# A change to a kernel

A Trainium2 kernel in Tile for eight cores. Each change is traced through the code before it is run; then its result is given, and at the end why.

## The inputs

From the reference program:

~~~python
D_MODEL = 2048
BATCH = 1
SEQ = 256
DEPTH = 1
CHUNK = 64
D_BRANCH = D_MODEL // 2
HEAD_DIM = 64
RWKV_HEADS = D_BRANCH // HEAD_DIM
ATTN_HEADS = D_BRANCH // HEAD_DIM
LORA_DECAY = 64
LORA_ICLR = 64
DECAY_SCALE = 0.606531
PAST_CHUNKS = 8
PAST = PAST_CHUNKS * CHUNK
BAND = (PAST_CHUNKS + 1) * CHUNK
REL_CLIP = 256
N_BRANCH = 2
NORM_EPS = 1e-6
GN_EPS = 64e-5
IN_SIZES = (D_BRANCH,) * 8 + (D_MODEL,) * 2
D_IN = sum(IN_SIZES)
kernel_name = "hybrid_rwkv7_chunkattn_gated_block"
_first_inputs = setup_float32
_narrow_inputs = setup_float32
~~~

The reference program's inputs, by name, type and shape, before any split over the cores:

~~~text
x: bfloat16 [1, 256, 2048]
pre_norm_g: bfloat16 [1, 2048]
post_norm_g: bfloat16 [1, 2048]
w_in: bfloat16 [1, 2048, 12288]
mu_rkv: bfloat16 [1, 3, 1024]
mu_wa: bfloat16 [1, 2, 2048]
w0: bfloat16 [1, 1024]
w1: bfloat16 [1, 2048, 64]
w2: bfloat16 [1, 64, 1024]
a0: bfloat16 [1, 1024]
a1: bfloat16 [1, 2048, 64]
a2: bfloat16 [1, 64, 1024]
k_k: bfloat16 [1, 1024]
k_a: bfloat16 [1, 1024]
r_k: bfloat16 [1, 16, 64]
ln_x_g: bfloat16 [1, 1024]
ln_x_b: bfloat16 [1, 1024]
rel_bias: bfloat16 [1, 16, 513]
w_branch_rwkv: bfloat16 [1, 1024, 2048]
w_branch_attn: bfloat16 [1, 1024, 2048]
b_merge: bfloat16 [1, 2, 2048]
w_out: bfloat16 [1, 2048, 2048]
~~~

## The kernel

This version passes the check below. Lines that stand in the diff are not repeated here, as marked.

~~~python
from concourse import mybir
import concourse.bass as bass
BF = mybir.dt.bfloat16
F = mybir.dt.float32
A = mybir.AluOpType
AF = mybir.ActivationFunctionType
X = mybir.AxisListType.X
GROUPS = [list(range(8))]
DECAY = 0.606531
def input_shard_spec():
    a = ("core_a", "core_b", "hbm")
    return {
        "mu_rkv": (None, None, a),
        "w0": (None, a), "a0": (None, a), "k_k": (None, a), "k_a": (None, a),
        "ln_x_g": (None, a), "ln_x_b": (None, a),
        "w2": (None, None, a), "a2": (None, None, a),
        "r_k": (None, a, None), "rel_bias": (None, a, None),
        "w_branch_rwkv": (None, None, a), "w_branch_attn": (None, None, a),
        "b_merge": (None, None, a), "w_out": (None, None, a),
        "post_norm_g": (None, a),
# ... lines 21 to 27 stand in the diff
    out = outs[0]
    TAGS = {"w_r": "wr", "evr": "wr", "w_k": "wk", "eva": "wk",
            "w_mr": "wmr", "evm0": "wmr", "w_ma": "wma", "evm1": "wma", "w_qa": "wqa", "evo0": "wqa", "w_ka": "wka", "evo1": "wka"}
    def T(shape, dt, name):
        return sb.tile(shape, dt, name=name, tag=TAGS.get(name, name))
    BUFS = {"c": 2, "pj": 2, "at": 2, "inv": 2}
    def PS(tag, dt=F):
        return pp.tile([128, 512 if dt == F else 1024], dt, name=tag, tag=tag, bufs=BUFS[tag])
    def mm(o, l, r, start=True, stop=True, **k):
        PE.matmul(o, l, r, start=start, stop=stop, **k)
    gm = T([12, 512], BF, "gm")
    nc.scalar.dma_start(out=gm[0:4, :], in_=ins["pre_norm_g"][0].rearrange("(q c) -> q c", q=4))
    nc.scalar.dma_start(out=gm[4:12, :], in_=ins["mu_wa"][0].rearrange("b (q c) -> (b q) c", q=4))
    xv = ins["x"][0].rearrange("(t p) d -> p t d", p=128)
    xq = [T([128, 2, 512], BF, f"x{q}") for q in range(4)]
    w1a1 = T([128, 2, 16, 64], BF, "w1a1")
    def load_x(q):
        nc.sync.dma_start(out=xq[q][:], in_=xv[:, :, 512 * q:512 * q + 512])
    load_x(0)
    for b, n in enumerate(("w1", "a1")):
        nc.sync.dma_start(out=w1a1[:, b].rearrange("p (q i) c -> p q i c", q=4),
                          in_=ins[n][0].rearrange("(q p i) c -> p q i c", q=4, p=128))
    for q in (1, 2, 3):
        load_x(q)
    pid = nc.sync.partition_id()
    rows = T([32, 128], BF, "rows")
    w2a2 = T([128, 128], BF, "w2a2")
    tiny = [(w2a2[0:64, :], ins["w2"][0]), (w2a2[64:128, :], ins["a2"][0]), (rows[0:3, :], ins["mu_rkv"][0])]
    late = []
    for i, n in enumerate(["w0", "a0", "k_k", "k_a", "ln_x_g", "ln_x_b"]):
        (tiny if i < 2 else late).append((rows[3 + i:4 + i, :], ins[n][:, :]))
    late.append((rows[9:10, :], ins["r_k"].rearrange("o h n -> o (h n)")))
    late.append((rows[10:14, :], ins["b_merge"][0].rearrange("b (t p) -> (b t) p", p=128)))
    def load_tiny(n):
        for _ in range(n):
            o, i = tiny.pop(0)
            nc.sync.dma_start(out=o, in_=i)
    wv = ins["w_in"][0].rearrange("(q p i) c -> p q i c", q=4, p=128)
    wg = {}
    def load_w(name, j):
        wg[name] = T([128, 16, 128], BF, "w_" + name)
        for q in range(4):
            nc.sync.dma_start(out=wg[name][:, 4 * q:4 * q + 4], in_=wv[:, q, :, bass.ds(pid * 128 + j * 1024, 128)])
            if tiny:
                load_tiny(1)
    load_w("k", 1)
    load_w("v", 2)
    load_w("r", 0)
    load_w("qa", 4)
    load_w("ka", 5)
    wb = {}
    def load_m(n, j):
        wg[n] = T([128, 16, 256], BF, "w_" + n)
        for q in range(4):
            nc.sync.dma_start(out=wg[n][:, 4 * q:4 * q + 4], in_=wv[:, q, :, bass.ds(pid * 256 + 8192 + j * 2048, 256)])
    def load_b(n, key):
        wb[n] = T([128, 8, 256], BF, "wb_" + n)
        nc.sync.dma_start(out=wb[n][:], in_=ins[key][0].rearrange("(r p) c -> p r c", p=128))
    load_m("ma", 1)
    bw = T([128, 2, 384], BF, "bw")
    rb = ins["rel_bias"]
    for h in range(2):
        rbv = rb[0, h:h + 1, 1:2]
        nc.sync.dma_start(out=bw[:, h, :], in_=bass.AP(rbv.tensor, rbv.offset, [[1, 128], [1, 384]]))
    load_w("va", 6)
    load_w("zr", 3)
    load_w("za", 7)
    load_b("a", "w_branch_attn")
    load_m("mr", 0)
    load_b("r", "w_branch_rwkv")
    wo = T([128, 16, 256], BF, "wo")
    nc.sync.dma_start(out=wo[:], in_=ins["w_out"][0].rearrange("(k p) c -> p k c", p=128))
    gpb = T([128, 256], BF, "gpb")
    gpv = ins["post_norm_g"]
    nc.sync.dma_start(out=gpb[:], in_=gpv[0:1, :].to_broadcast([128, 256]))
    ones = T([128, 128], BF, "ones")
    ident = T([128, 128], BF, "ident")
    V.memset(ones[:], 1.0)
    P.affine_select(ident[:], ones[:], [[-1, 128]], A.is_equal, 0.0, base=0, channel_multiplier=1)
    for o, i in late:
        P.dma_start(out=o, in_=i)
    onesb = T([128, 512], BF, "onesb")
    V.memset(onesb[:], 1.0)
    onesf = T([128, 128], F, "onesf")
    V.memset(onesf[:], 1.0)
    identf = T([128, 128], F, "identf")
    V.tensor_copy(identf[:], ident[:])
    neghalf = T([128, 2], F, "neghalf")
    V.memset(neghalf[:], -0.5)
    bones = T([128, 128], BF, "bones")
    V.memset(bones[:], 0.0)
    V.memset(bones[0:64, 0:64], 1.0)
    V.memset(bones[64:128, 64:128], 1.0)
    hsel = T([128, 2], BF, "hsel")
    V.memset(hsel[:], 0.0)
    V.memset(hsel[0:64, 0:1], 1.0)
    V.memset(hsel[64:128, 1:2], 1.0)
    zeros = T([128, 128], BF, "zeros")
    V.memset(zeros[:], 0.0)
    cmat = T([128, 128], BF, "cmat")
    V.scalar_tensor_tensor(cmat[:], bones[:], -1.0 / 64, ident[:], A.mult, A.add)
    identc2 = T([128, 2, 64], BF, "identc2")
    for i in range(2):
# ... lines 131 to 136 stand in the diff
    hT = T([128, 16, 256], BF, "hT")
    g32 = T([128, 4, 4], F, "g32")
    muwa = T([128, 2, 4, 4], BF, "muwa")
    ssq = T([128, 2, 4], F, "ssq")
    junk = T([128, 512], BF, "junk")
    junka = T([128, 512], BF, "junka")
    wd = T([128, 2, 16, 64], BF, "wd")
    lba = T([128, 257], F, "lba")
    V.memset(lba[:, 0:1], 0.0)
    E = mybir.EngineType
    warm = T([128, 2], BF, "warm")
    S.activation(warm[:], ones[:, 0:2], AF.Tanh)
    with tc.manual_schedule(engines={E.PE, E.Activation, E.DVE}):
        wps = PS("pj")
        for _ in range(6):
            mm(wps[:, 0:512], ones[:], onesb[:])
        gps = PS("c", BF)
        gpv = gps[:, 0:48].rearrange("p (i n) -> p i n", i=4)
        for i in range(4):
            PE.transpose(gpv[:, i, :], gm[0:12, i::4], ident[0:12, 0:12])
        V.tensor_copy(g32[:], gpv[:, :, 0:4].rearrange("p i q -> p q i"))
        V.tensor_copy(muwa[:], gpv[:, :, 4:12].rearrange("p i (b q) -> p b q i", b=2))
        mu16 = muwa[:].rearrange("p b q i -> p b (q i)")
        def turn(q):
            tp = PS("c" if q % 2 else "at", BF)
            tpv = tp[:].rearrange("p (k t) -> p k t", k=4)
            for i in range(4):
                for j in range(2):
                    PE.transpose(tpv[:, i, 128 * j:128 * j + 128], xq[q][:, j, i::4], ident[:])
            na = 4 if q == 0 else 2
            for i in range(na):
                S.activation(hT[:, 4 * q + i, :], tpv[:, i, :], AF.Copy, scale=g32[:, q, i:i + 1])
            return tpv[:, na:4], na
        def turn_v(q, rest):
            tpv, na = rest
            V.tensor_tensor(hT[:, 4 * q + na:4 * q + 4, :], tpv,
                            g32[:, q, na:4].unsqueeze(2).to_broadcast([128, 4 - na, 256]), A.mult)
        def stat(e, q):
            for j in range(2):
                xs_ = xq[q][:, j, :]
                if e is S:
                    S.activation(junka[:], xs_, AF.Square, accum_out=ssq[:, j, q:q + 1])
                else:
                    V.scalar_tensor_tensor(junk[:], xs_, 1.0, xs_, A.mult, A.mult, accum_out=ssq[:, j, q:q + 1])
        lp1, lp0 = PS("inv"), PS("inv")
        def lora(l, w, q):
            for k in range(4 * q, 4 * q + 4):
                for b in range(2):
                    mm(l[64 * b:64 * b + 64, 0:256], w[:, b, k, :], hT[:, k, :], start=(k == 0), stop=(k == 15))
        def warm_up(n):
            for _ in range(n):
                mm(wps[:, 0:512], ones[:], onesb[:])
        turn(0)
        warm_up(2)
        V.tensor_tensor(wd[:, 0], w1a1[:, 0], mu16[:, 0].unsqueeze(2).to_broadcast([128, 16, 64]), A.mult)
        P.tensor_tensor(wd[:, 1], w1a1[:, 1], mu16[:, 1].unsqueeze(2).to_broadcast([128, 16, 64]), A.mult)
        r1 = turn(1)
        turn_v(1, r1)
        warm_up(1)
        lora(lp0, w1a1, 0)
        r2 = turn(2)
        turn_v(2, r2)
        lora(lp0, w1a1, 1)
        r3 = turn(3)
        turn_v(3, r3)
        for q in (2, 3):
            lora(lp0, w1a1, q)
        for q in range(4):
            lora(lp1, wd, q)
        for q in (0, 1):
            stat(V, q)
        for q in (2, 3):
            stat(S, q)
        vps = PS("at", BF)
        PE.transpose(vps[:, 0:14], rows[0:14, :], ident[0:14, 0:14])
        vec = T([128, 14], F, "vec")
        V.tensor_copy(vec[:], vps[:, 0:14])
        MU = lambda i: vec[:, i:i + 1]
        KK, KA, LG, LB = vec[:, 5:6], vec[:, 6:7], vec[:, 7:8], vec[:, 8:9]
        vec2 = T([128, 10], F, "vec2")
        V.tensor_scalar(vec2[:, 0:3], vec[:, 0:3], -1.0, 1.0, A.mult, A.add)
        V.tensor_scalar(vec2[:, 3:5], vec[:, 3:5], 0.5, None, A.mult)
        V.tensor_scalar(vec2[:, 5:6], KA, 0.5, None, A.mult)
        V.tensor_scalar(vec2[:, 6:7], KA, -0.5, 1.0, A.mult, A.add)
        bmh = T([128, 4], F, "bmh")
        V.tensor_scalar(bmh[:], vec[:, 10:14], 0.5, None, A.mult)
        rkones = T([128, 128], BF, "rkones")
        V.tensor_scalar(rkones[:], bones[:], vec[:, 9:10], None, A.mult)
        rstd = T([128, 2], F, "rstd")
        V.tensor_reduce(rstd[:], ssq[:], X, A.add)
        V.tensor_scalar(rstd[:], rstd[:], 1.0 / 2048, 1e-6, A.mult, A.add)
        P.tensor_tensor(rstd[:], rstd[:], neghalf[:], A.pow)
# ... lines 229 to 256 stand in the diff
    V.tensor_tensor(lt[:], lt[:], lba[:, 0:256], A.add)
    V.tensor_tensor(lt[:], lt[:], lba[:, 1:257], A.subtract)
# ... lines 259 to 264 stand in the diff
    tw = T([128, 256], F, "tw")
# ... lines 266 to 271 stand in the diff
    L5 = T([128, 4, 65], F, "L5")
    fl = lambda t: t.rearrange("p c t -> p (c t)")
    V.tensor_tensor_scan(fl(L5[:]), fl(rst[:]), fl(lw[:]), 0.0, A.mult, A.add)
    c4 = lambda t: t.rearrange("p (c t) -> p c t", t=64)
    eP, eI, eV = (T([128, 256], BF, n) for n in ("eP", "eI", "eV"))
# ... lines 277 to 319 stand in the diff
                    cs = slice(128 * j + 64 * f, 128 * j + 64 * f + 64)
# ... lines 321 to 349 stand in the diff
            for f in range(2):
                mm(ps[HF[f], 64 * h:64 * h + 64], TT1[HF[f], j, h, :], identc2[HF[f], 0, :])
        t1 = T([128, 2, 64], BF, f"T1_{j}")
        evac(j, t1[:], ps[:, 0:128].rearrange("p (h t) -> p h t", h=2))
# ... lines 354 to 368 stand in the diff
                for f in range(2):
                    mm(tps[HF[f], 128 + 64 * h:192 + 64 * h], xs[j][HF[f], h, :], TTc[j][HF[f], h, :])
            if not last:
                for h in range(2):
                    for f in range(2):
                        mm(tps[HF[f], 64 * h:64 * h + 64], TTc[j][HF[f], h, :], xs[j][HF[f], h, :])
            tt = T([128, 2, 2, 64], BF, f"TTn{b}_{j}")
            if last:
                evac(j, tt[:, 1], tps[:, 128:256].rearrange("p (h t) -> p h t", h=2))
# ... lines 378 to 479 stand in the diff
                o = yp[HF[f], HF[h]]
                mm(o, LrkT[HF[f], j, h, :], Vn[j][HF[f], HF[h]], start=False, stop=False)
                mm(o, LrbT[HF[f], j, h, :], H[j][HF[f], h, :], start=False, stop=(j == 0 and f == 0 and h == 1))
        for f in range(2):
# ... lines 484 to 517 stand in the diff
            bt_ = T([128, n], BF, f"bias{h}{j}")
            hi = 255 + 128 * j
# ... lines 520 to 559 stand in the diff
        mm(op_[hs, 0:256], va[:, 0, hs], PT[:, h, 0, :], stop=False)
        mm(op_[hs, 128:256], va[:, 1, hs], PT[:, h, 1, 128:256], start=False)
    ya = T([128, 256], BF, "ya")
# ... lines 563 to 606 stand in the diff
        ps = PS("at")
        for q in range(16):
            mm(ps[:, 0:256], evm[:, q // 2, q % 2, :], wo[:, q, :], start=(q == 0), stop=(q == 15))
        jk = T([128, 256], BF, f"jk{j}")
        sc = T([128, 1], F, f"sc{j}")
        S.activation(jk[:], ps[:, 0:256], AF.Square, scale=0.5, accum_out=sc[:])
        V.scalar_tensor_tensor(om[:, 0:256], ps[:, 0:256], 0.5, gpb[:], A.mult, A.mult)
        V.tensor_copy(om[:, 256:257], sc[:])
        V.tensor_tensor(om[:, 257:258], sc[:], om[:, 256:257], A.subtract)
        evo = T([128, 8, 258], BF, f"evo{j}")
        _bcast(tc, evo, om[:], "R p c -> S p R c", f"o{j}")
        tot = T([128, 1], F, f"tot{j}")
        V.tensor_reduce(tot[:], evo[:, :, 256:258], mybir.AxisListType.XY, A.add)
        V.tensor_scalar(tot[:], tot[:], 1.0 / 2048, 1e-6, A.mult, A.add)
        P.tensor_tensor(tot[:], tot[:], neghalf[:, 0:1], A.pow)
        for q in range(4):
            res = T([128, 2, 256], BF, f"res{j}{q}")
            if q % 2 == 0:
                V.tensor_scalar(res[:], evo[:, 2 * q:2 * q + 2, 0:256], tot[:], None, A.mult)
            else:
                S.activation(res[:], evo[:, 2 * q:2 * q + 2, 0:256], AF.Copy, scale=tot[:])
# ... lines 628 to 643 stand in the diff
        inc = cc.remote_dma_broadcast_einops(dst[:], src, remote_sem=s, repeat=pat)
        cc.wait_inc(s, inc, acquire=[dst[:]])
~~~

## The check

Each version is built for the chip and then run in the instruction-level simulator with its race detector on. The run must end, and the outputs must be finite and agree with the reference within bounds. A version can fail by a data race, a semaphore race, a deadlock, NaN or inf, wrong values, a read of memory that it has not written, or a refusal by the build. The simulator fills memory that was never written with NaN and refuses most reads of bytes that still belong to an earlier tile. Tile gives a tile its slot at its first write; tiles of one tag take their slots in the order in which the code first writes them, while other ready work may be reordered; a deadlock over slots is found when the kernel is built.

## Change 1, to the kernel above

~~~diff
--- before.py
+++ after.py
@@ -21,7 +21,8 @@
     }
 def kernel(tc, ins, outs):
     with tc.sbuf_pool(name="sb", bufs=1) as sb, tc.psum_pool(name="ps", bufs=1) as pp:
-        _body(tc, ins, outs, sb, pp)
+        with tc.manual_schedule(engines={mybir.EngineType.PE}):
+            _body(tc, ins, outs, sb, pp)
 def _body(tc, ins, outs, sb, pp):
     nc = tc.nc
     V, S, P, PE = nc.vector, nc.scalar, nc.gpsimd, nc.tensor
@@ -131,6 +132,28 @@
         V.tensor_tensor(identc2[:, i], ident[:, 0:64], ident[:, 64:128], A.add)
     lev = [1, 2, 4, 8, 16, 32]
     lm = {}
+    I32 = mybir.dt.int32
+    ti, si, xi = (T([128, 64], I32, n) for n in ("ti", "si", "xi"))
+    P.iota(ti[:], [[1, 64]], base=0, channel_multiplier=0)
+    P.iota(si[:], [[0, 64]], base=0, channel_multiplier=1)
+    V.tensor_scalar(si[:], si[:], 63, None, A.bitwise_and)
+    V.tensor_tensor(xi[:], ti[:], si[:], A.bitwise_xor)
+    tf, sf, xf = (T([128, 64], F, n) for n in ("tf", "sf", "xf"))
+    for o_, i_ in ((tf, ti), (sf, si), (xf, xi)):
+        V.tensor_copy(o_[:], i_[:])
+    mskT = T([128, 2, 64], BF, "mskT")
+    V.tensor_tensor(mskT[:, 0, :], tf[:], sf[:], A.is_gt)
+    V.tensor_tensor(mskT[:, 1, :], tf[:], sf[:], A.is_ge)
+    cb = {}
+    for b in lev:
+        cb[b] = T([128, 64], BF, f"cb{b}")
+        V.scalar_tensor_tensor(cb[b][:], xf[:], float(b), mskT[:, 0, :], A.is_ge, A.mult)
+    for b in lev:
+        if b == 32:
+            lm[b] = cb[b]
+        else:
+            lm[b] = T([128, 64], BF, f"lm{b}")
+            V.tensor_tensor(lm[b][:], cb[b][:], cb[2 * b][:], A.subtract)
     rst = T([128, 4, 65], F, "rst")
     V.memset(rst[:], 1.0)
     V.memset(rst[:, :, 0:1], 0.0)
@@ -229,28 +252,46 @@
         dg = T([128, 2, 128], F, "dg")
         for j in range(2):
             V.tensor_scalar(dg[:, j, :], identf[:], rstd[:, j:j + 1], None, A.mult)
+    rbc = T([128, 256], F, "rbc")
+    def rbc_matmul():
         rps = PS("c")
         mm(rps[:, 0:256], onesf[:], dg[:].rearrange("p a b -> p (a b)"))
-        rbc = T([128, 256], F, "rbc")
         S.activation(rbc[:], rps[:, 0:256], AF.Copy)
-    mskT = T([128, 2, 64], BF, "mskT")
-    for i, op in ((0, A.is_gt), (1, A.is_ge)):
-        mf = T([128, 128], BF, f"mf{i}")
-        P.affine_select(mf[:], bones[:], [[1, 128]], op, 0.0, base=0, channel_multiplier=-1)
-        P.tensor_tensor(mskT[:, i, :], mf[:, 0:64], mf[:, 64:128], A.add)
-    for b in lev:
-        m = T([128, 128], BF, f"lmf{b}")
-        nb = 64 // b
-        P.memset(m[:], 0.0)
-        P.memset(m[:].rearrange("p (n h b) -> p n h b", h=2, b=b)[:, :, 1, :], 1.0)
-        m3 = m[:].rearrange("p (n c) -> p n c", c=2 * b)
-        P.affine_select(m3, m3, [[-2 * b, nb], [0, 2 * b]], A.is_ge, 0.0, base=0, channel_multiplier=1)
-        P.affine_select(m3, m3, [[2 * b, nb], [0, 2 * b]], A.is_ge, 0.0, base=b - 1, channel_multiplier=-1)
-        lm[b] = T([128, 64], BF, f"lm{b}")
-        P.tensor_tensor(lm[b][:], m[:, 0:64], m[:, 64:128], A.add)
-    def proj(ps_ap, w, c0=0):
-        for k in range(16):
-            mm(ps_ap, w[:, k, c0:c0 + 128], hT[:, k, :], start=(k == 0), stop=(k == 15))
+    queue = []
+    def fill(n):
+        while n > 0 and queue:
+            try:
+                n -= next(queue[0])
+            except StopIteration:
+                queue.pop(0)
+    def drain():
+        fill(1 << 20)
+    def gproj(w, done, c0=0):
+        ps = PS("pj")
+        for k_ in range(16):
+            mm(ps[:, 0:256], w[:, k_, c0:c0 + 128], hT[:, k_, :], start=(k_ == 0), stop=(k_ == 15))
+            if k_ < 15:
+                yield 1
+        done(ps)
+        yield 1
+    raws, shf = {}, {}
+    for n in "kvr":
+        raws[n] = T([128, 257], F, "raw_" + n)
+        V.memset(raws[n][:, 0:1], 0.0)
+    def shifted(n):
+        idx = "rkv".index(n)
+        def done(ps):
+            raw = raws[n]
+            V.tensor_tensor(raw[:, 1:257], ps[:, 0:256], rbc[:], A.mult)
+            tmp = T([128, 256], F, "tmp_" + n)
+            S.activation(tmp[:], raw[:, 1:257], AF.Copy, scale=vec2[:, idx:idx + 1])
+            shf[n] = T([128, 256], BF, "t_" + n)
+            V.scalar_tensor_tensor(shf[n][:], raw[:, 0:256], MU(idx), tmp[:], A.mult, A.add)
+        return gproj(wg[n], done)
+    queue += [shifted("k")]
+    drain()
+    k = shf["k"]
+    rbc_matmul()
     lt = T([128, 256], F, "lt")
     V.tensor_tensor(lba[:, 1:257], lp1[:, 0:256], rbc[:], A.mult)
     V.tensor_tensor(lt[:], lp0[:, 0:256], rbc[:], A.mult)
@@ -259,6 +300,13 @@
     lsb = T([128, 256], BF, "lsb")
     S.activation(lsb[0:64, :], lt[0:64, :], AF.Tanh)
     S.activation(lsb[64:128, :], lt[64:128, :], AF.Copy)
+    sq = T([128, 256], BF, "sq")
+    S.activation(sq[:], k[:], AF.Square, scale=KK)
+    kkr, kf, k2, bb = (T([128, 256], BF, n) for n in ("kkr", "kf", "k2", "bb"))
+    V.tensor_scalar(kkr[:], k[:], KK, None, A.mult)
+    queue += [shifted("v")]
+    drain()
+    v = shf["v"]
     l2 = PS("c"), PS("c")
     mm(l2[0][:, 0:256], w2a2[0:64, :], lsb[0:64, :])
     mm(l2[1][:, 0:256], w2a2[64:128, :], lsb[64:128, :])
@@ -266,6 +314,12 @@
     ta = T([128, 256], BF, "ta")
     S.activation(tw[:], l2[0][:, 0:256], AF.Tanh, scale=0.5, bias=vec2[:, 3:4])
     S.activation(ta[:], l2[1][:, 0:256], AF.Tanh, scale=0.5, bias=vec2[:, 4:5])
+    sps = PS("at")
+    for j in range(2):
+        mm(sps[:, 2 * j:2 * j + 2], sq[:, 128 * j:128 * j + 128], hsel[:])
+    nn = T([128, 4], F, "nn")
+    V.tensor_scalar(nn[:], sps[:, 0:4], 1e-24, -2.0, A.max, A.mult)
+    V.reciprocal(nn[:], nn[:])
     lw = T([128, 4, 65], F, "lw")
     V.memset(lw[:, :, 0:1], 0.0)
     V.tensor_scalar(lw[:, :, 1:65], tw[:].rearrange("p (c t) -> p c t", t=64), -DECAY / 2, -DECAY / 2, A.mult, A.add)
@@ -277,43 +331,55 @@
     PC = T([128, 4], F, "PC")
     S.activation(c4(eI[:]), L5[:, :, 1:65], AF.Exp, scale=-1.0)
     S.activation(c4(eV[:]), L5[:, :, 0:64], AF.Exp)
-    S.activation(PC[:], L5[:, :, 64], AF.Exp)
-    S.activation(c4(eP[:]), L5[:, :, 1:65], AF.Exp)
-    def shifted(n):
-        idx = "rkv".index(n)
-        ps = PS("pj")
-        proj(ps[:, 0:256], wg[n])
-        raw = T([128, 257], F, "raw_" + n)
-        V.memset(raw[:, 0:1], 0.0)
-        V.tensor_tensor(raw[:, 1:257], ps[:, 0:256], rbc[:], A.mult)
-        tmp = T([128, 256], F, "tmp_" + n)
-        S.activation(tmp[:], raw[:, 1:257], AF.Copy, scale=vec2[:, idx:idx + 1])
-        t = T([128, 256], BF, "t_" + n)
-        V.scalar_tensor_tensor(t[:], raw[:, 0:256], MU(idx), tmp[:], A.mult, A.add)
-        return t
-    k = shifted("k")
-    sq = T([128, 256], BF, "sq")
-    S.activation(sq[:], k[:], AF.Square, scale=KK)
-    sps = PS("c")
-    for j in range(2):
-        mm(sps[:, 2 * j:2 * j + 2], sq[:, 128 * j:128 * j + 128], hsel[:])
-    nn = T([128, 4], F, "nn")
-    V.tensor_scalar(nn[:], sps[:, 0:4], 1e-24, -2.0, A.max, A.mult)
-    V.reciprocal(nn[:], nn[:])
-    kkr, kf, k2, bb = (T([128, 256], BF, n) for n in ("kkr", "kf", "k2", "bb"))
-    V.tensor_scalar(kkr[:], k[:], KK, None, A.mult)
     V.tensor_scalar(kf[:], ta[:], vec2[:, 5:6], vec2[:, 6:7], A.mult, A.add)
     V.scalar_tensor_tensor(bb[:], ta[:], 1.0, kkr[:], A.add, A.mult)
     AR = T([128, 2, 256], BF, "AR")
     bt, kt, be, ke, rk = (T([128, 256], BF, n) for n in ("bt", "kt", "be", "ke", "rk"))
+    V.tensor_tensor(bt[:], bb[:], eI[:], A.mult)
     V.tensor_tensor(AR[:, 0, :], kkr[:], eV[:], A.mult)
-    V.tensor_tensor(bt[:], bb[:], eI[:], A.mult)
+    queue += [shifted("r")]
+    drain()
+    r = shf["r"]
+    qT, kT = T([128, 256], BF, "qT"), T([128, 256], BF, "kT")
+    va = T([128, 2, 128], BF, "va")
+    def done_q(ps):
+        V.scalar_tensor_tensor(qT[:], ps[:, 0:256], 0.125, rbc[:], A.mult, A.mult)
+    def done_k(ps):
+        V.tensor_tensor(kT[:], ps[:, 0:256], rbc[:], A.mult)
+    def gva():
+        for j in range(2):
+            ps = PS("pj")
+            for kb in range(16):
+                mm(ps[:, 0:128], hT[:, kb, 128 * j:128 * j + 128], wg["va"][:, kb, :], start=(kb == 0), stop=(kb == 15))
+                if kb < 15:
+                    yield 0.5
+            S.activation(va[:, j, :], ps[:, 0:128], AF.Copy, scale=rstd[:, j:j + 1])
+            yield 0.5
+    sil = {}
+    def gsilu(n):
+        def done(ps):
+            zs = T([128, 256], F, "zs_" + n)
+            V.tensor_tensor(zs[:], ps[:, 0:256], rbc[:], A.mult)
+            th = T([128, 256], F, "th_" + n)
+            S.activation(th[:], zs[:], AF.Tanh, scale=0.5)
+            sil[n] = T([128, 256], F, "sl_" + n)
+            V.scalar_tensor_tensor(sil[n][:], th[:], 1.0, zs[:], A.add, A.mult)
+        return gproj(wg[n], done)
+    tg = {n: T([128, 2, 256], F, "tg" + n) for n in ("ma", "mr")}
+    def ggate(n, ct):
+        bi = 0 if n == "mr" else 1
+        def done(ps):
+            g = T([128, 256], F, f"g{n}{ct}")
+            V.tensor_tensor(g[:], ps[:, 0:256], rbc[:], A.mult)
+            S.activation(tg[n][:, ct], g[:], AF.Tanh, scale=0.5, bias=bmh[:, 2 * bi + ct:2 * bi + ct + 1])
+        return gproj(wg[n], done, 128 * ct)
+    queue += [gproj(wg["qa"], done_q), gproj(wg["ka"], done_k), ggate("ma", 0), ggate("ma", 1), gva(), gsilu("zr"), gsilu("za"),
+              ggate("mr", 0)]
     HF = [slice(0, 64), slice(64, 128)]
-    LabT = T([128, 2, 2, 64], BF, "LabT")
-    def prod(l, i):
+    def prod(l, i, tag="c"):
         pvs = []
         for h in range(2):
-            ps = PS("c")
+            ps = PS(tag)
             pv = ps[:, 0:128].rearrange("p (j t) -> p j t", j=2)
             for j in range(2):
                 for f in range(2):
@@ -321,29 +387,94 @@
                     mm(pv[HF[f], j, :], l[HF[h], cs], AR[HF[h], i, cs])
             pvs.append(pv)
         return pvs
+    def evac(j, o, i):
+        if j:
+            S.activation(o, i, AF.Copy)
+        else:
+            V.tensor_copy(o, i)
     pvs = prod(bt, 0)
+    LabT = T([128, 2, 2, 64], BF, "LabT")
     for j in range(2):
         for h in range(2):
             n1 = nn[:, 2 * j + h:2 * j + h + 1]
-            if h == 0:
+            if j:
                 S.activation(LabT[:, j, h, :], pvs[h][:, j, :], AF.Copy, scale=n1)
             else:
                 V.tensor_scalar(LabT[:, j, h, :], pvs[h][:, j, :], n1, None, A.mult)
     LT = {}
     lab4 = LabT[:].rearrange("p j h t -> p (j h) t")
+    TT1 = T([128, 2, 2, 64], BF, "TT1")
     for b in lev:
         LT[b] = T([128, 2, 2, 64], BF, f"LT{b}")
-        e = V if b in (1, 2, 4) else P
-        e.tensor_tensor(LT[b][:].rearrange("p j h t -> p (j h) t"), lab4, lm[b][:].unsqueeze(1).to_broadcast([128, 4, 64]), A.mult)
-    TT1 = T([128, 2, 2, 64], BF, "TT1")
-    V.tensor_tensor(TT1[:].rearrange("p j h t -> p j (h t)"), LT[1][:].rearrange("p j h t -> p j (h t)"),
-                    identc2[:].rearrange("p h t -> p (h t)").unsqueeze(1).to_broadcast([128, 2, 128]), A.add)
+        V.tensor_tensor(LT[b][:].rearrange("p j h t -> p (j h) t"), lab4, lm[b][:].unsqueeze(1).to_broadcast([128, 4, 64]), A.mult)
+        if b == 1:
+            V.tensor_tensor(TT1[:].rearrange("p j h t -> p j (h t)"), LT[1][:].rearrange("p j h t -> p j (h t)"),
+                            identc2[:].rearrange("p h t -> p (h t)").unsqueeze(1).to_broadcast([128, 2, 128]), A.add)
+    S.activation(PC[:], L5[:, :, 64], AF.Exp)
+    S.activation(c4(eP[:]), L5[:, :, 1:65], AF.Exp)
+    V.tensor_tensor(k2[:], k[:], kf[:], A.mult)
+    V.tensor_tensor(kt[:], k2[:], eI[:], A.mult)
+    V.tensor_tensor(AR[:, 1, :], r[:], eP[:], A.mult)
+    pcb = PC[:].unsqueeze(2).to_broadcast([128, 4, 64])
+    P.tensor_tensor(c4(be[:]), c4(bt[:]), pcb, A.mult)
+    P.tensor_tensor(c4(ke[:]), c4(kt[:]), pcb, A.mult)
+    dps = {}
+    for c in (1, 2):
+        dps[c] = T([128, 128], BF, f"dp{c}")
+        P.tensor_scalar(dps[c][:], ident[:], PC[:, c:c + 1], None, A.mult)
+    P.tensor_tensor(rk[:], r[:], k2[:], A.mult)
+    Wm, Bn, Kn, Vn = {}, {}, {}, {}
+    LakT, LrbT, LrkT = (T([128, 2, 2, 64], BF, n) for n in ("LakT", "LrbT", "LrkT"))
+    ms = lambda i: mskT[:, i, :].unsqueeze(1).to_broadcast([128, 2, 64])
+    def side_lak():
+        pvs = prod(kt, 0)
+        for h in range(2):
+            V.tensor_tensor(LakT[:, :, h, :], pvs[h], ms(0), A.mult)
+    def side_nat(j):
+        js = slice(128 * j, 128 * j + 128)
+        tp = PS("c")
+        mm(tp[:, 0:128], v[:, js], cmat[:])
+        mm(tp[:, 128:256], AR[:, 0, js], ident[:])
+        mm(tp[:, 256:384], ke[:, js], ident[:])
+        mm(tp[:, 384:512], be[:, js], ident[:])
+        W = T([128, 2, 128], BF, f"W{j}")
+        kv = T([128, 2, 128], BF, f"kvn{j}")
+        S.activation(kv[:, 1, :], tp[:, 0:128], AF.Copy)
+        S.activation(W[:, :, 0:64], tp[:, 128:256].rearrange("p (h d) -> p h d", h=2), AF.Copy)
+        V.tensor_copy(kv[:, 0, :], tp[:, 256:384])
+        bn = T([128, 2, 64], BF, f"bn{j}")
+        for h in range(2):
+            V.tensor_scalar(bn[:, h, :], tp[:, 384 + 64 * h:448 + 64 * h], nn[:, 2 * j + h:2 * j + h + 1], None, A.mult)
+        Kn[j], Vn[j] = kv[:, 0, :], kv[:, 1, :]
+        Bn[j] = bn[:].rearrange("p h d -> p (h d)")
+        Wm[j] = W
+    def side_lv():
+        for j in range(2):
+            lv = PS("c")
+            for h in range(2):
+                for f in range(2):
+                    mm(lv[HF[f], 64 * h:64 * h + 64], LakT[HF[f], j, h, :], Vn[j][HF[f], HF[h]])
+            evac(j, Wm[j][:, :, 64:128], lv[:, 0:128].rearrange("p (h d) -> p h d", h=2))
+    def side_lrb():
+        pvs = prod(bt, 1)
+        for j in range(2):
+            for h in range(2):
+                V.scalar_tensor_tensor(LrbT[:, j, h, :], pvs[h][:, j, :], nn[:, 2 * j + h:2 * j + h + 1], mskT[:, 1, :], A.mult, A.mult)
+    def side_lrk():
+        pvs = prod(kt, 1)
+        for h in range(2):
+            V.tensor_tensor(LrkT[:, :, h, :], pvs[h], ms(1), A.mult)
+    bv = T([128, 256], F, "bv")
+    def side_bonus():
+        bps = PS("at")
+        mm(bps[:, 0:256], rkones[:], rk[:])
+        V.tensor_tensor(bv[:], bps[:, 0:256], v[:], A.mult)
+    sides = [side_lak, lambda: side_nat(0), lambda: side_nat(1), side_lv, side_lrb, side_lrk, side_bonus]
+    def side():
+        if sides:
+            sides.pop(0)()
+    fill(7)
     Tc, TTc = {}, {}
-    def evac(j, o, i):
-        if j:
-            S.activation(o, i, AF.Copy)
-        else:
-            V.tensor_copy(o, i)
     for j in range(2):
         ps = PS("inv")
         for h in range(2):
@@ -354,15 +485,20 @@
         Tc[j], TTc[j] = t1[:], TT1[:, j]
     for b in lev[1:]:
         last = b == lev[-1]
-        xs = {}
+        xs, xp = {}, {}
         for j in range(2):
-            xps = PS("inv")
-            mm(xps[:, 0:128], ident[:], identc2[:].rearrange("p h t -> p (h t)"), stop=False)
+            xp[j] = PS("inv")
+            mm(xp[j][:, 0:128], ident[:], identc2[:].rearrange("p h t -> p (h t)"), stop=False)
+        fill(2)
+        for j in range(2):
             for h in range(2):
                 for f in range(2):
-                    mm(xps[HF[f], 64 * h:64 * h + 64], LT[b][HF[f], j, h, :], Tc[j][HF[f], h, :], start=False, stop=(h == 1))
+                    mm(xp[j][HF[f], 64 * h:64 * h + 64], LT[b][HF[f], j, h, :], Tc[j][HF[f], h, :], start=False, stop=(h == 1))
             xs[j] = T([128, 2, 64], BF, f"X{b}_{j}")
-            evac(j, xs[j][:], xps[:, 0:128].rearrange("p (h t) -> p h t", h=2))
+            evac(j, xs[j][:], xp[j][:, 0:128].rearrange("p (h t) -> p h t", h=2))
+        fill(3)
+        if b > 2:
+            side()
         for j in range(2):
             tps = PS("inv")
             for h in range(2):
@@ -378,102 +514,69 @@
             else:
                 evac(j, tt[:], tps[:, 0:256].rearrange("p (a h t) -> p a h t", a=2, h=2))
             Tc[j], TTc[j] = tt[:, 0], tt[:, 1]
-    v = shifted("v")
-    V.tensor_tensor(k2[:], k[:], kf[:], A.mult)
-    V.tensor_tensor(kt[:], k2[:], eI[:], A.mult)
-    pcb = PC[:].unsqueeze(2).to_broadcast([128, 4, 64])
-    P.tensor_tensor(c4(be[:]), c4(bt[:]), pcb, A.mult)
-    P.tensor_tensor(c4(ke[:]), c4(kt[:]), pcb, A.mult)
-    r = shifted("r")
-    V.tensor_tensor(AR[:, 1, :], r[:], eP[:], A.mult)
-    P.tensor_tensor(rk[:], r[:], k2[:], A.mult)
-    Wm, Bn, Kn, Vn = {}, {}, {}, {}
-    LakT = T([128, 2, 2, 64], BF, "LakT")
-    LrbT = T([128, 2, 2, 64], BF, "LrbT")
-    LrkT = T([128, 2, 2, 64], BF, "LrkT")
-    ms = lambda i: mskT[:, i, :].unsqueeze(1).to_broadcast([128, 2, 64])
-    pvs = prod(kt, 0)
-    for h in range(2):
-        V.tensor_tensor(LakT[:, :, h, :], pvs[h], ms(0), A.mult)
-    for j in range(2):
-        js = slice(128 * j, 128 * j + 128)
-        tp = PS("c")
-        mm(tp[:, 0:128], AR[:, 0, js], ident[:])
-        mm(tp[:, 128:256], be[:, js], ident[:])
-        mm(tp[:, 256:384], ke[:, js], ident[:])
-        mm(tp[:, 384:512], v[:, js], cmat[:])
-        W = T([128, 2, 128], BF, f"W{j}")
-        kv = T([128, 2, 128], BF, f"kvn{j}")
-        S.activation(kv[:], tp[:, 256:512].rearrange("p (a b) -> p a b", a=2), AF.Copy)
-        S.activation(W[:, :, 0:64], tp[:, 0:128].rearrange("p (h d) -> p h d", h=2), AF.Copy)
-        bn = T([128, 2, 64], BF, f"bn{j}")
-        for h in range(2):
-            S.activation(bn[:, h, :], tp[:, 128 + 64 * h:192 + 64 * h], AF.Copy, scale=nn[:, 2 * j + h:2 * j + h + 1])
-        Kn[j], Vn[j] = kv[:, 0, :], kv[:, 1, :]
-        Bn[j] = bn[:].rearrange("p h d -> p (h d)")
-        Wm[j] = W
-        lv = PS("c")
-        for h in range(2):
-            for f in range(2):
-                mm(lv[HF[f], 64 * h:64 * h + 64], LakT[HF[f], j, h, :], Vn[j][HF[f], HF[h]])
-        V.tensor_copy(W[:, :, 64:128], lv[:, 0:128].rearrange("p (h d) -> p h d", h=2))
-    pvs = prod(bt, 1)
-    for j in range(2):
-        for h in range(2):
-            V.scalar_tensor_tensor(LrbT[:, j, h, :], pvs[h][:, j, :], nn[:, 2 * j + h:2 * j + h + 1], mskT[:, 1, :], A.mult, A.mult)
-    pvs = prod(kt, 1)
-    for h in range(2):
-        V.tensor_tensor(LrkT[:, :, h, :], pvs[h], ms(1), A.mult)
+        fill(1)
+        if b > 2:
+            side()
+    fill(3)
     G, H, ZT = {}, {}, {}
     flat = lambda t: t.rearrange("p h d -> p (h d)")
-    dps = {}
-    for c in (1, 2):
-        dps[c] = T([128, 128], BF, f"dp{c}")
-        P.tensor_scalar(dps[c][:], ident[:], PC[:, c:c + 1], None, A.mult)
-    for j in range(2):
-        ps = PS("c")
+    for j in range(2):
+        ps = PS("inv")
         for h in range(2):
             for f in range(2):
                 mm(ps[HF[f], 128 * h:128 * h + 128], TTc[j][HF[f], h, :], Wm[j][HF[f], h, :])
         gh = T([128, 2, 2, 64], BF, f"GH{j}")
-        gv, pv = gh[:].rearrange("p a h d -> p h a d"), ps[:, 0:256].rearrange("p (h a d) -> p h a d", h=2, a=2)
-        if j:
-            S.activation(gv, pv, AF.Copy)
-        else:
-            V.tensor_copy(gv, pv)
+        evac(j, gh[:].rearrange("p a h d -> p h a d"), ps[:, 0:256].rearrange("p (h a d) -> p h a d", h=2, a=2))
         G[j], H[j] = gh[:, 0], gh[:, 1]
-    MT, St = {}, {}
-    for c in range(3):
+    while sides:
+        side()
+    fill(2)
+    MT, St, sps_ = {}, {}, {}
+    MTv = {}
+    def m_t(c):
         j, rs = c // 2, HF[c % 2]
+        ps = PS("inv")
+        mm(ps[:, 0:128], ident[:], dps[c][:], stop=False)
+        mm(ps[:, 0:128], flat(G[j][rs]), Bn[j][rs], start=False)
+        MT[c] = T([128, 128], BF, f"MT{c}")
+        V.tensor_tensor(MT[c][:], ps[:, 0:128], bones[:], A.mult)
+    def s_local(c):
+        j, rs = c // 2, HF[c % 2]
+        sps_[c] = PS("c")
+        mm(sps_[c][:, 0:128], Bn[j][rs], flat(H[j][rs]), stop=False)
+        mm(sps_[c][:, 0:128], Kn[j][rs], Vn[j][rs], start=False, stop=(c == 0))
+    def s_step(c):
         if c > 0:
-            ps = PS("c")
-            mm(ps[:, 0:128], ident[:], dps[c][:], stop=False)
-            mm(ps[:, 0:128], flat(G[j][rs]), Bn[j][rs], start=False)
-            m = T([128, 128], BF, f"MT{c}")
-            V.tensor_tensor(m[:], ps[:, 0:128], bones[:], A.mult)
-            MT[c] = m
-        ps = PS("c")
-        mm(ps[:, 0:128], Bn[j][rs], flat(H[j][rs]), stop=False)
-        mm(ps[:, 0:128], Kn[j][rs], Vn[j][rs], start=False, stop=(c == 0))
-        if c > 0:
-            mm(ps[:, 0:128], MT[c][:], St[c][:], start=False)
-        s = T([128, 128], BF, f"St{c + 1}")
-        V.tensor_tensor(s[:], ps[:, 0:128], bones[:], A.mult)
-        St[c + 1] = s
-    for j in range(2):
+            mm(sps_[c][:, 0:128], MT[c][:], St[c][:], start=False)
+        St[c + 1] = T([128, 128], BF, f"St{c + 1}")
+        V.tensor_tensor(St[c + 1][:], sps_[c][:, 0:128], bones[:], A.mult)
+    def z_t(j):
         z = T([128, 128], BF, f"ZT{j}")
         for f in range(2):
-            zp = PS("c")
+            zp = PS("inv")
             mm(zp[:, 0:64], ident[:], AR[:, 1, 128 * j + 64 * f:128 * j + 64 * f + 64], stop=False)
             for h in range(2):
-                mm(zp[HF[h], 0:64], G[j][HF[f], h, :], LrbT[HF[f], j, h, :], start=False)
+                mm(zp[HF[h], 0:64], G[j][HF[f], h, :], LrbT[HF[f], j, h, :], start=False, stop=True)
             S.activation(z[:, HF[f]], zp[:, 0:64], AF.Copy)
         ZT[j] = z
+    s_local(0)
+    s_step(0)
+    m_t(1)
+    s_local(1)
+    m_t(2)
+    fill(3)
+    s_step(1)
+    z_t(0)
+    s_local(2)
+    fill(3)
+    s_step(2)
+    z_t(1)
+    fill(2)
     yr = T([128, 256], BF, "yr")
-    epsg = {}
-    ynT = {}
+    yps = {}
     for j in range(2):
         yp = PS("c")
+        yps[j] = yp
         mm(yp[:, 0:128], zeros[:], ident[:], stop=False)
         for f in range(2):
             for h in range(2):
@@ -484,34 +587,21 @@
             c = 2 * j + f
             if c > 0:
                 mm(yp[HF[f], 0:128], ZT[j][:, HF[f]], St[c][:], start=False)
-        gss = T([128, 2], F, f"gss{j}")
-        ysq = T([128, 2, 64], BF, f"ysq{j}")
+    gss = T([128, 2, 2], F, "gss")
+    ysq = T([128, 2, 2, 64], BF, "ysq")
+    for j in range(2):
         for h in range(2):
-            S.activation(ysq[:, h, :], yp[:, HF[h]], AF.Square, scale=0.125, accum_out=gss[:, h:h + 1])
-        V.tensor_scalar(gss[:], gss[:], 64e-5, None, A.add)
-        P.tensor_tensor(gss[:], gss[:], neghalf[:], A.pow)
-        yn = T([128, 128], BF, f"yn{j}")
-        V.tensor_scalar(yn[:, 0:64], yp[:, 0:64], gss[:, 0:1], None, A.mult)
-        S.activation(yn[:, 64:128], yp[:, 64:128], AF.Copy, scale=gss[:, 1:2])
-        ytp = PS("c", BF)
-        PE.transpose(ytp[:, 0:128], yn[:], ident[:])
-        ynT[j] = ytp
-        if j == 0:
-            zr = _silu(nc, T, PS, proj, wg, rbc, "zr")
-            bps = PS("at")
-            mm(bps[:, 0:256], rkones[:], rk[:])
-            bv = T([128, 256], F, "bv")
-            V.tensor_tensor(bv[:], bps[:, 0:256], v[:], A.mult)
-            V.scalar_tensor_tensor(bv[:], bv[:], LB, zr[:], A.add, A.mult)
-            gs = T([128, 256], F, "gs")
-            V.tensor_scalar(gs[:], zr[:], LG, None, A.mult)
-        js = slice(128 * j, 128 * j + 128)
-        t1 = T([128, 128], F, f"t1{j}")
-        V.tensor_tensor(t1[:], ytp[:, 0:128], gs[:, js], A.mult)
-        V.tensor_tensor(yr[:, js], t1[:], bv[:, js], A.add)
-    evr = T([128, 8, 256], BF, "evr")
-    _bcast(tc, evr, yr[:], "R p t -> S p R t", "r")
-    bias = {}
+            S.activation(ysq[:, j, h, :], yps[j][:, HF[h]], AF.Square, scale=0.125, accum_out=gss[:, j, h:h + 1])
+    g4 = gss[:].rearrange("p j h -> p (j h)")
+    V.tensor_scalar(g4, g4, 64e-5, None, A.add)
+    P.tensor_tensor(g4, g4, neghalf[:, 0:1].to_broadcast([128, 4]), A.pow)
+    yns = {}
+    for j in range(2):
+        yns[j] = T([128, 128], BF, f"yn{j}")
+        V.tensor_scalar(yns[j][:, 0:64], yps[j][:, 0:64], gss[:, j, 0:1], None, A.mult)
+        S.activation(yns[j][:, 64:128], yps[j][:, 64:128], AF.Copy, scale=gss[:, j, 1:2])
+    PT = T([128, 2, 2, 256], BF, "PT")
+    bias, prb = {}, {}
     for h in range(2):
         for j in range(2):
             n = 128 * (j + 1)
@@ -520,40 +610,59 @@
             P.tensor_copy(bt_[:], bw[:, h, hi - n + 1:hi + 1][:, ::-1])
             P.memset(bt_[0:64, n - 64:n], -1e30)
             bias[h, j] = bt_
-    qT, kT = T([128, 256], BF, "qT"), T([128, 256], BF, "kT")
-    ps = PS("pj")
-    proj(ps[:, 0:256], wg["qa"])
-    V.scalar_tensor_tensor(qT[:], ps[:, 0:256], 0.125, rbc[:], A.mult, A.mult)
-    ps = PS("pj")
-    proj(ps[:, 0:256], wg["ka"])
-    V.tensor_tensor(kT[:], ps[:, 0:256], rbc[:], A.mult)
-    va = T([128, 2, 128], BF, "va")
-    for j in range(2):
-        ps = PS("pj")
-        for kb in range(16):
-            mm(ps[:, 0:128], hT[:, kb, 128 * j:128 * j + 128], wg["va"][:, kb, :], start=(kb == 0), stop=(kb == 15))
-        S.activation(va[:, j, :], ps[:, 0:128], AF.Copy, scale=rstd[:, j:j + 1])
-    PT = T([128, 2, 2, 256], BF, "PT")
-    for h in range(2):
-        hs = HF[h]
-        for j in range(2):
-            n = 128 * (j + 1)
-            sp = PS("at")
-            mm(sp[:, 0:n], qT[hs, 128 * j:128 * j + 128], kT[hs, 0:n], stop=False)
-            mm(sp[:, 0:n], ident[:], bias[h, j][:], start=False)
-            mx = T([128, 1], F, f"mx{h}{j}")
-            V.tensor_reduce(mx[:], sp[:, 0:n], X, A.max, negate=True)
-            pr = T([128, n], BF, f"pr{h}{j}")
-            rsum = T([128, 1], F, f"rsum{h}{j}")
-            S.activation(pr[:], sp[:, 0:n], AF.Exp, bias=mx[:], accum_out=rsum[:])
-            V.reciprocal(rsum[:], rsum[:])
-            pn = T([128, n], BF, f"pn{h}{j}")
-            V.tensor_scalar(pn[:], pr[:], rsum[:], None, A.mult)
-            tp = PS("at", BF)
-            for kt_ in range(j + 1):
-                PE.transpose(tp[:, 128 * kt_:128 * kt_ + 128], pn[:, 128 * kt_:128 * kt_ + 128], ident[:])
-            S.activation(PT[:, h, 0:j + 1, 128 * j:128 * j + 128], tp[:, 0:n].rearrange("p (k q) -> p k q", q=128), AF.Copy)
-    za = _silu(nc, T, PS, proj, wg, rbc, "za")
+    def score(h, j):
+        hs, n = HF[h], 128 * (j + 1)
+        sp = PS("at")
+        mm(sp[:, 0:n], ident[:], bias[h, j][:], stop=False)
+        mm(sp[:, 0:n], qT[hs, 128 * j:128 * j + 128], kT[hs, 0:n], start=False)
+        mx = T([128, 1], F, f"mx{h}{j}")
+        V.tensor_reduce(mx[:], sp[:, 0:n], X, A.max, negate=True)
+        pr = T([128, n], BF, f"pr{h}{j}")
+        rsum = T([128, 1], F, f"rsum{h}{j}")
+        S.activation(pr[:], sp[:, 0:n], AF.Exp, bias=mx[:], accum_out=rsum[:])
+        V.reciprocal(rsum[:], rsum[:])
+        pn = T([128, n], BF, f"pn{h}{j}")
+        V.tensor_scalar(pn[:], pr[:], rsum[:], None, A.mult)
+        prb[h, j] = pn
+    def flip(h, j):
+        n = 128 * (j + 1)
+        tp = PS("inv", BF)
+        for kt_ in range(j + 1):
+            PE.transpose(tp[:, 128 * kt_:128 * kt_ + 128], prb[h, j][:, 128 * kt_:128 * kt_ + 128], ident[:])
+        evac(j, PT[:, h, 0:j + 1, 128 * j:128 * j + 128], tp[:, 0:n].rearrange("p (k q) -> p k q", q=128))
+    fill(8)
+    score(0, 0)
+    score(0, 1)
+    fill(10)
+    gs = T([128, 256], F, "gs")
+    for j in range(2):
+        js = slice(128 * j, 128 * j + 128)
+        ytp = PS("inv", BF)
+        PE.transpose(ytp[:, 0:128], yns[j][:], ident[:])
+        if j == 0:
+            while "zr" not in sil:
+                fill(1)
+            zr = sil["zr"]
+            V.scalar_tensor_tensor(bv[:], bv[:], LB, zr[:], A.add, A.mult)
+            V.tensor_scalar(gs[:], zr[:], LG, None, A.mult)
+        t1 = T([128, 128], F, f"t1{j}")
+        V.tensor_tensor(t1[:], ytp[:, 0:128], gs[:, js], A.mult)
+        V.tensor_tensor(yr[:, js], t1[:], bv[:, js], A.add)
+    evr = T([128, 8, 256], BF, "evr")
+    _bcast(tc, evr, yr[:], "R p t -> S p R t", "r")
+    flip(0, 0)
+    score(1, 0)
+    fill(3)
+    flip(0, 1)
+    score(1, 1)
+    fill(8)
+    flip(1, 0)
+    fill(4)
+    flip(1, 1)
+    while "za" not in sil:
+        fill(1)
+    fill(4)
+    za = sil["za"]
     op_ = PS("at")
     for h in range(2):
         hs = HF[h]
@@ -563,44 +672,36 @@
     V.scalar_tensor_tensor(ya[:], op_[:, 0:256], 0.5, za[:], A.mult, A.mult)
     eva = T([128, 8, 256], BF, "eva")
     _bcast(tc, eva, ya[:], "R p t -> S p R t", "a")
-    def gates(j):
+    drain()
+    ua = T([128, 2, 256], F, "ua")
+    def branch_a(ct):
+        ps = PS("at")
+        for R in range(8):
+            mm(ps[:, 0:256], wb["a"][:, R, 128 * ct:128 * ct + 128], eva[:, R, :], start=(R == 0), stop=(R == 7))
+        V.scalar_tensor_tensor(ua[:, ct], tg["ma"][:, ct], 1.0, ps[:, 0:256], A.add, A.mult)
+    evms = {}
+    def branch_r(j):
         js = slice(128 * j, 128 * j + 128)
-        tg = {}
-        for bi, n in ((1, "ma"), (0, "mr")):
-            ps = PS("pj")
-            pv = ps[:, 0:256].rearrange("p (c t) -> p c t", c=2)
-            for ct in range(2):
-                for k_ in range(16):
-                    mm(pv[:, ct, :], wg[n][:, k_, 128 * ct:128 * ct + 128], hT[:, k_, js], start=(k_ == 0), stop=(k_ == 15))
-            g = T([128, 2, 128], F, f"g{n}{j}")
-            V.tensor_tensor(g[:], pv, rbc[:, js].unsqueeze(1).to_broadcast([128, 2, 128]), A.mult)
-            g_ = T([128, 2, 128], F, f"tg{n}{j}")
-            for ct in range(2):
-                S.activation(g_[:, ct], g[:, ct], AF.Tanh, scale=0.5, bias=bmh[:, 2 * bi + ct:2 * bi + ct + 1])
-            tg[n] = g_
-        P.tensor_scalar(tg["mr"][:], tg["mr"][:], 0.5, 0.5, A.mult, A.add)
-        return tg
-    def branch(n, ev, j):
-        ps = PS("at")
+        ps = PS("c")
         pv = ps[:, 0:256].rearrange("p (c t) -> p c t", c=2)
         for ct in range(2):
             for R in range(8):
-                mm(pv[:, ct, :], wb[n][:, R, 128 * ct:128 * ct + 128], ev[:, R, 128 * j:128 * j + 128], start=(R == 0), stop=(R == 7))
-        return pv
-    evms = {}
-    for j in range(2):
-        tg = gates(j)
-        pa = branch("a", eva, j)
-        ua = T([128, 2, 128], F, f"ua{j}")
-        V.scalar_tensor_tensor(ua[:], tg["ma"][:], 1.0, pa, A.add, A.mult)
-        pr_ = branch("r", evr, j)
+                mm(pv[:, ct, :], wb["r"][:, R, 128 * ct:128 * ct + 128], evr[:, R, js], start=(R == 0), stop=(R == 7))
         ur = T([128, 2, 128], F, f"ur{j}")
-        V.tensor_tensor(ur[:], pr_, tg["mr"][:], A.mult)
+        V.tensor_tensor(ur[:], pv, hg[:, :, js], A.mult)
         mg = T([128, 2, 128], BF, f"mg{j}")
-        V.tensor_tensor(mg[:], ur[:], ua[:], A.add)
-        evm = T([128, 8, 2, 128], BF, f"evm{j}")
-        _bcast(tc, evm, mg[:], "R p c t -> S p R c t", f"m{j}")
-        evms[j] = evm
+        V.tensor_tensor(mg[:], ur[:], ua[:, :, js], A.add)
+        evms[j] = T([128, 8, 2, 128], BF, f"evm{j}")
+        _bcast(tc, evms[j], mg[:], "R p c t -> S p R c t", f"m{j}")
+    branch_a(0)
+    branch_a(1)
+    hg = T([128, 2, 256], F, "hg")
+    queue += [ggate("mr", 1)]
+    drain()
+    for ct in range(2):
+        P.tensor_scalar(hg[:, ct], tg["mr"][:, ct], 0.5, 0.5, A.mult, A.add)
+    branch_r(0)
+    branch_r(1)
     for j in range(2):
         evm = evms[j]
         om = T([128, 258], BF, f"om{j}")
@@ -628,16 +729,6 @@
             fr = res[:].rearrange("p r c -> p (r c)")
             V.tensor_tensor(fr, fr, xq[q][:, j, :], A.add)
             (nc.sync if q % 2 == 0 else nc.scalar).dma_start(out=out[0, 128 * j:128 * j + 128, 512 * q:512 * q + 512], in_=fr)
-def _silu(nc, T, PS, proj, wg, rbc, n):
-    ps = PS("pj")
-    proj(ps[:, 0:256], wg[n])
-    zs = T([128, 256], F, "zs_" + n)
-    nc.vector.tensor_tensor(zs[:], ps[:, 0:256], rbc[:], A.mult)
-    th = T([128, 256], F, "th_" + n)
-    nc.scalar.activation(th[:], zs[:], AF.Tanh, scale=0.5)
-    o = T([128, 256], F, "sl_" + n)
-    nc.vector.scalar_tensor_tensor(o[:], th[:], 1.0, zs[:], A.add, A.mult)
-    return o
 def _bcast(tc, dst, src, pat, stream):
     with tc.collective(replica_groups=GROUPS, shared_outs=[dst[:]], sems=1, stream=stream) as cc:
         (s,) = cc.sems
~~~

### Trace

1. The hunks, in order.
- Hunk 1 wraps `_body` in `manual_schedule(engines={PE})`, so TensorE follows code order.
- Hunk 2 builds `mskT` and `lm[b]` from iotas `ti, si`, their xor `xi` and floats `tf, sf, xf` instead of `affine_select`.
- Hunk 3 moves `rbc` out of the inner schedule into `rbc_matmul()`, and adds `queue`, `fill`, `drain`, `gproj` (tag `pj`) and a generator form of `shifted`; `k` is now computed here.
- Hunks 4 and 5 move `sq`, `kkr`, `v`, `sps` (tag `at`) and `nn` earlier.
- Hunk 6 reorders `bt`, `AR`, `r`, and defines `done_q`, `done_k`, `gva`, `gsilu`, `ggate` and a queue of eight generators.
- Hunk 7 moves `evac`, `be`, `ke`, `dps`, and turns the `c`-tag products into seven `sides`.
- Hunks 8 to 10 interleave `fill` and `side` with the `inv` levels and split the state recurrence.
- Hunks 11 and 12 merge `gss`/`ysq` and split `score`/`flip` over `at` and `inv`.
- Hunks 13 and 14 split the branches, add `ua` and `hg`, and drop `_silu`.

2. Hunk 1. Does a fixed TensorE order conflict with the `c` ring of two? The early users are `gps`, `turn(1)`, `turn(3)`, then `rps`, then the pair `l2`. Each is read by VectorE or ScalarE before the second later tile of the tag needs its slot. `lp1, lp0` occupy both `inv` slots until the `lba` and `lt` products; the next `inv` tile is the `T1_` one, written later. No cycle arises from the slot counts alone here.

3. Hunk 2. With `si = partition & 63`, `xi = ti ^ si`. `tf > sf` gives the strict mask and `tf >= sf` the inclusive one. `cb[b]` is `(xf >= b) * mask`; for b=1, `lm[1] = cb[1] - cb[2]` selects xor equal to 1. For b=16, `cb[16] - cb[32]` selects xor 16 to 31; for b=32, `cb[32]` selects 32 to 63. In every case the highest differing bit is b and t exceeds s, which is the block level wanted. The loop building every `cb` finishes before any `cb[2 * b]` is read. All operands are in SBUF, and values stay below 64, well inside fp32 exactness. This closes.

4. Hunk 3, the generator. `fill(n)` executes `n -= next(queue[0])`. `drain()` is `fill(1 << 20)`, so it runs until the queue is empty. For `gproj(wg["k"], done)`, trip 0 issues the matmul with `start=True` and yields 1; trip 7 issues a middle matmul and yields 1; trip 15 issues the matmul with `stop=True`, skips the yield, calls `done(ps)`, then yields 1. The next call raises `StopIteration` and the entry is popped. So `drain()` cannot return before `done` has been executed.

5. Hunk 3, who writes `rbc` before `done` reads it? The statements at body level run as follows:
- `rbc = T([128, 256], F, "rbc")` makes the tile and writes nothing.
- `def rbc_matmul():` only defines the function; its `S.activation(rbc[:], rps[:, 0:256], AF.Copy)` is not emitted yet.
- `queue += [shifted("k")]` then `drain()`. By step 4 this emits `V.tensor_tensor(raw[:, 1:257], ps[:, 0:256], rbc[:], A.mult)`.
- `k = shf["k"]`, and only then `rbc_matmul()`.

The read of `rbc` is therefore traced before its only write.

6. Could another line supply those bytes, or could the order be rescued? The diff deletes the old `rbc = T(...)` from inside the inner schedule, and the old `S.activation` now sits inside the function. The one call is after the drain. The name `rbc` has a private tag, since `TAGS` does not contain it, so no other tile feeds it. Could reordering of ready work put the ScalarE write first? Dependences follow the traced access history: read then write makes the write wait for the read, not the reverse. The write is held behind the faulty read.

The read also precedes the tile's first write, when the tile has no slot. Whether that shows at build or at run, the access is to memory never written. The whole 128 by 256 fp32 operand is involved, on every schedule. The fault is certain.

7. The remaining uses of `rbc`. `lba[:, 1:257]` and `lt` follow `rbc_matmul()`. `shifted("v")` and `shifted("r")` drain later, and the gate and silu generators start at `fill(7)`. All of these have a writer; only the `k` path lacks one.

8. Hunks 4 to 6. `sq`, `kkr` and `sps` read `k`, which is assigned, though its contents derive from step 5. `vec2` and `MU` come from the inner schedule and are written. `kkr` precedes `bb`, `eI` and `eV` precede `bt` and `AR[:, 0]`, and `ta` precedes `kf`. These orders close.

9. Hunks 7 to 9. Do the `sides` run before their consumers? `if b > 2: side()` occurs twice for b=4, 8, 16 and 32, eight chances for seven entries. `side_lv` is fourth, after both `side_nat`, so `Wm[j]` exists; `while sides` covers any left. `xp[0]` and `xp[1]` take both `inv` slots, and the two `tps` need the `evac` of `xp[0]` and of `xp[1]`, both already emitted. The interleaved `fill(2)` writes a `pj` bank, so the zero region that the Trainium skill's PSUM page gives a `first_mm` matmul, one 2 KiB bank on the quadrants written, does not reach `xp`.

10. Hunks 10 to 14. `s_local(2)` takes the `c` slot freed by `St1`, and `s_local(1)` is closed by `s_step(1)` before that. `yps` then holds both `c` slots until the `yn` reads, and `branch_r` is later. `hg` is assigned before `branch_r(0)`, and `ggate("mr", 1)` drains before the `evm0` write into the shared `wmr` tag. These close.

11. Weighing. Only step 5 leaves a fault. It is met near the start, on the first projection, and does not depend on timing. NaN in `raw_k` would be its consequence if the read were let through, and a scheduler stall is a lesser possibility since the unslotted tile is read. The forecast is a read of `rbc` before anything has written it.

Verdict before the run: it reads memory that it has not written, or goes out of bounds (chance of passing: 4 in 100).

### Result

The version read memory that it had not written, or went out of bounds.

~~~text
concourse.bass_interp.WorkerFailure: Worker process crashed during simulation: 1 (exit code 1), 2 (exit code 1), 3 (exit code 1), 4 (exit code 1), 5 (exit code 1), 6 (exit code 1), 7 (exit code 1), 8 (exit code 1)
Worker 1 raised RuntimeError: Attempt to read data for sbuf tensor rbc_436 (id: 74) accessed memory that's uninitialized
(The other workers' errors are in this exception's `raised`, and on stderr.)
~~~

## Trying a fix

Step 5 of the trace found this fault. The message's uninitialized sbuf tensor `rbc_436`, reported by worker 1 while all eight workers crashed, is the `rbc` that `drain()` reads for the `k` projection before `rbc_matmul()` writes it. The write must be emitted before `done`; placing it after fifteen `k` matmuls keeps the projection ahead.

~~~diff
--- before.py
+++ after.py
@@ -290,7 +290,8 @@
         return gproj(wg[n], done)
     queue += [shifted("k")]
+    fill(15)
+    rbc_matmul()
     drain()
     k = shf["k"]
-    rbc_matmul()
     lt = T([128, 256], F, "lt")
     V.tensor_tensor(lba[:, 1:257], lp1[:, 0:256], rbc[:], A.mult)
~~~

`fill(15)` stops at the yield of trip 14, so `done` has not run; `rbc` is then written, and `drain()` issues the last matmul and the read. The open `pj` group and the `c` tile of `rps` are live together, in different banks, so neither clears the other's bits. No tile is added. The remaining risk is a later fault that the early stop hid; the printed orders show none. Chance of passing: 88 in 100.

The patched version passed the check.

The run confirms that `rbc` is now written before `done` reads it; the patched version was not run on a chip. The patch cures the fault. The first fifteen `k` matmuls stay ahead of `rbc_matmul()`, and only the sixteenth now follows it. Calling `rbc_matmul()` before the queue starts would also mend the read, but puts it ahead of the whole projection. No hunk was tested alone.

## Why change 1 failed

The deciding rule is in the code's trace order: a read traced before a tile's only write waits for no write of that tile, and the later write is ordered behind it. Before the change, `S.activation(rbc[:], rps[:, 0:256], AF.Copy)` stood inline in the inner schedule, ahead of `k = shifted("k")`, so every product with `rbc` waited for it. A chip would be harmed too: the k projection would be scaled by whatever those SBUF bytes held (not run).

The trace in hindsight. The cause was reached, in step 5, with step 4 showing that `drain()` cannot return before `done`. Step 6 left open "Whether that shows at build or at run"; the result settles it: at run. Step 11's "a scheduler stall is a lesser possibility" is settled too, as the program built.

Step 9's slot count stands: the `inv` ring is two, and both `evac` calls precede `tps`. Step 10's `c` count stands as well: `s_local(0)` and `s_local(1)` take the ring's two slots in turn, and `s_step(0)` writes `St1`, freeing the first. The patched version passed with both orders unchanged.

Steps 1 and 10 are false in their hunk numbers: the diff has thirteen hunks, not fourteen. `gss` and `ysq` are merged in hunk 10, `score` and `flip` are split in hunk 11, the branches are split in hunk 12, and `_silu` is dropped in hunk 13. Step 3 is false in "values stay below 64": the iota of `si` runs to 127 before the `bitwise_and`. Step 1 is also false in calling all seven `sides` `c`-tag products: `side_bonus` uses tag `at`. Step 7 is false in starting the gate and silu generators at `fill(7)`: that call runs only seven trips of the `qa` generator, and they start in later fills. Step 8 is loose in saying that `sps` reads `k`: it reads `sq`. None of these slips touches the verdict.

To carry over. When inline code becomes generators run from a queue, find at which trip each closure reads its outer tiles, and check that the call writing those tiles is issued before the `fill` or `drain` that reaches that trip.
